# A change to a kernel

A Trainium2 kernel in Tile. Each change is traced through the code before it is run; then its result is given, and at the end why.

## The inputs

From the reference program:

~~~python
D_MODEL = 1024
BATCH = 1
SEQ = 256
DEPTH = 2
HEAD_DIM = 64
D_MIX = D_MODEL
POOL_WIDTH = D_MIX // 4
POOL_WINDOWS = (2, 4, 8, 16)
POOL_GROUP = POOL_WIDTH // len(POOL_WINDOWS)
MOBA_WIDTH = D_MIX // 4
MOBA_HEADS = MOBA_WIDTH // HEAD_DIM
MOBA_BLOCK = 256
MOBA_TOPK = 3
MOBA_QCHUNK = 32
DIL_WIDTH = D_MIX // 4
DIL_HEADS = DIL_WIDTH // HEAD_DIM
DILATIONS = ((128, 1), (512, 4), (2048, 16))
CONV_WIDTH = D_MIX - POOL_WIDTH - MOBA_WIDTH - DIL_WIDTH
CONV_KERNEL = 31
ROPE_THETA = 500000.0
ROPE_DIMS = HEAD_DIM // 4
D_FF = 2816
RMS_EPS = 1e-6
LN_EPS = 1e-5
NEG_INF = -1e30
OFF_POOL = 0
OFF_MOBA = OFF_POOL + POOL_WIDTH
OFF_DIL = OFF_MOBA + 3 * MOBA_WIDTH
OFF_CONV = OFF_DIL + 3 * DIL_WIDTH
D_IN = OFF_CONV + 2 * CONV_WIDTH
GRID_W = 64
CTX_LEN = 256
EPS = 1e-6
NEG_INF_2 = -1e30
MIX_WIDTH = D_MODEL
A_GROUPS = 4
A_CHUNK = 128
A_WIDTH = MIX_WIDTH // 2
A_GDIM = A_WIDTH // A_GROUPS
B_HEADS = 8
B_WIDTH = MIX_WIDTH - A_WIDTH
B_HDIM = B_WIDTH // B_HEADS
def setup_inputs(seed=0):
    out = dict(first_inputs(seed))
    for name, value in second_inputs(seed + 1).items():
        if name != "x":
            out[name + "_2"] = value
    return out
def setup_inputs(seed=0):
    import zlib
    import numpy as np
    out = dict(_drawn_inputs(seed))
    spreads = {}
    factors = {'conv_b': 6.396,
     'conv_ln_b': 8.0,
     'a_b_s_2': 3.235,
     'a_v_g_2': 5.624,
     'b_rpb_2': 6.343,
     'c_q_g_2': 8.0,
     'c_k_g_2': 8.0,
     'conv_b_2': 5.417}
    for name, (base, spread) in spreads.items():
        noise = np.random.default_rng([zlib.crc32(name.encode()), seed]).standard_normal(out[name].shape)
        drawn = base * np.exp(spread * noise) if base else spread * noise
        out[name] = __import__('jax').numpy.asarray(drawn.astype(out[name].dtype))
    for name, factor in factors.items():
        out[name] = (out[name] * factor).astype(out[name].dtype)
    return out
~~~

## The kernel

This version passes the check below. Parts that the changes do not touch are left out, as marked.

~~~python
import math
from contextlib import ExitStack
import numpy as np
import concourse.bass as bass
import concourse.tile as tile
from concourse import mybir
F32 = mybir.dt.float32
F32R = mybir.dt.float32r
I32 = mybir.dt.int32
AF = mybir.ActivationFunctionType
ALU = mybir.AluOpType
AX = mybir.AxisListType
PSUM = bass.MemoryType.PSUM
NOSYNC = mybir.DependencyInfo(mybir.DependencyClass.NoSync, mybir.DependencyReason.DATA)
D, DFF, S = 1024, 2816, 256
KD, KF = D // 128, DFF // 128
# ... lines 17 to 20 left out
def _const_tables():
    col = {}
    parts = []
    def put(name, arr):
        arr = np.asarray(arr, np.float32).reshape(128, -1)
        o = sum(p.shape[1] for p in parts)
        col[name] = (o, o + arr.shape[1])
        parts.append(arr)
    put("ident", np.eye(128))
# ... lines 30 to 36 left out
    w = np.stack([np.repeat(wnd[j], 64) for j in range(2)], axis=1).astype(np.float64)
# ... lines 38 to 47 left out
    return np.ascontiguousarray(np.concatenate(parts, axis=1)), col
# ... lines 49 to 55 left out
def _cols(v):
    v = np.asarray(v)
    return np.ascontiguousarray(v.reshape(-1, 128).T)
# ... lines 59 to 64 left out
def _layout(inputs):
    x = {n: np.asarray(v) for n, v in inputs.items()}
    a = {n: x[n] for n in _PLAIN}
    a["x"] = x["x"].reshape(S, D)
    a["ctx_2"] = x["ctx_2"].reshape(S, D)
    a["pos"] = x["positions"].reshape(2, 128).T
    for f in ("ffn1", "ffn2"):
        for n in ("gate", "up"):
            a[f"{f}_{n}"] = np.stack([_fm(w, 0, DFF) for w in x[f"{f}_{n}"]])
        a[f"{f}_down"] = np.stack([_tm(w, 0, D) for w in x[f"{f}_down"]])
    a["w_in_fm"] = np.stack([np.concatenate([_fm(w, 1792, 2304), _fm(w, 0, 256)]) for w in x["w_in"]])
    a["w_in_tm"] = np.stack([_tm(w, 256, 1792) for w in x["w_in"]])
    a["w_out"] = x["w_out"].reshape(2, 4, 2, 128, D).transpose(0, 1, 3, 2, 4)
# ... lines 78 to 80 left out
    a["w_out_ab"] = _tm(x["w_out_ab_2"][0], 0, D)
    a["w_qkv"] = _tm(x["w_qkv_c_2"][0], 0, 1536)
    a["w_out_c"] = _tm(x["w_out_c_2"][0], 0, D)
    a["w_up"] = np.stack([_fm(w, 0, 2 * DFF) for w in x["w_up_2"]])
    a["w_down"] = np.stack([_tm(w, 0, D) for w in x["w_down_2"]])
    col, parts = {}, []
    def put(name, arr):
        o = sum(p.shape[1] for p in parts)
        col[name] = (o, o + arr.shape[1])
        parts.append(arr)
    for n in ("ffn1_norm", "mix_norm", "ffn2_norm", "pool_scale", "conv_w", "conv_b", "conv_ln_g",
              "conv_ln_b", "a_v_g_2", "conv_w_2", "conv_b_2", "norm_g_2", "c_2", "c_ctx_2", "b_ada_2"):
# ... lines 93 to 100 left out
    return {n: np.ascontiguousarray(v) for n, v in a.items()}, col, ccol
_PLAIN = ["final_norm", "w_ada_2", "b_ada_2", "norm_g_2", "a_b_s_2", "c_q_g_2", "c_k_g_2"]
def build(tc, a, out, col, ccol, stop=99):
    nc = tc.nc
    V, A, P, T = nc.vector, nc.scalar, nc.gpsimd, nc.tensor
    with ExitStack() as ctx:
        _build(ctx, tc, nc, V, A, P, T, a, out, col, ccol, stop)
def _build(ctx, tc, nc, V, A, P, T, a, out, col, ccol, stop):
    def pool(name, bufs, space=None, stack=None, side=None):
        kw = dict(space=space) if space is not None else {}
        if side is not None:
            kw["side"] = side
        return (stack or ctx).enter_context(tc.tile_pool(name=name, bufs=bufs, reuse_waits="tile", **kw))
    const = pool("const", 1)
# ... lines 115 to 119 left out
    cst = const.tile([128, a["consts"].shape[1]], F32, name="cst")
    nc.sync.dma_start(cst, a["consts"])
    par = const.tile([128, a["params"].shape[1]], F32, name="par")
    nc.sync.dma_start(par, a["params"])
    def C(name):
        lo, hi = ccol[name]
        return cst[:, lo:hi]
    def pcol(name, i):
        lo, _ = col[name]
        return par[:, lo + i:lo + i + 1]
    ident = C("ident")
    def load_w(src, split=2):
        _, k, n = src.shape
        raw = wraw.tile([128, 2048], F32, name="raw")[:, :k * n].rearrange("p (k n) -> p k n", n=n)
        nc.sync.dma_start(raw, src)
        hi = whi.tile([128, 2048], F32R, name="hi")[:, :k * n].rearrange("p (k n) -> p k n", n=n)
        lo = wlo.tile([128, 2048], F32R, name="lo")[:, :k * n].rearrange("p (k n) -> p k n", n=n)
        step = -(-k // split)
        for k0 in range(0, k, step):
            s = slice(k0, min(k, k0 + step))
            A.activation(hi[:, s], raw[:, s], AF.Copy)
            V.tensor_tensor(lo[:, s], raw[:, s], hi[:, s].bitcast(F32), op=ALU.subtract)
        return hi, lo
    def mm3(ps, l, r, li, ri, start, stop):
        lh, ll = l[0][li], l[1][li]
        rh, rl = r[0][ri], r[1][ri]
        f = T.matmul(ps, lh, rh, start=start, stop=False, skip_group_check=True)
        T.matmul(ps, lh, rl, start=False, stop=False, skip_group_check=True)
        e = T.matmul(ps, ll, rh, start=False, stop=stop, skip_group_check=True)
# ... lines 149 to 151 left out
    def split(hi, lo, src, scale=None):
        A.activation(hi, src, AF.Copy)
        V.tensor_tensor(lo, src, hi.bitcast(F32), op=ALU.subtract)
    def rsqrt(v, n, root=1.0):
        y, t, w, z = (small.tile([128, n], F32, name=f"rs{i}", tag=f"rs{i}_{n}") for i in range(4))
        V.tensor_scalar(y.bitcast(I32), v.bitcast(I32), -0.5, float(0x5F3759DF), op0=ALU.mult, op1=ALU.add)
        V.tensor_tensor(t, y, y, op=ALU.mult)
        V.tensor_scalar(z, y, 0.375, None, op0=ALU.mult)
        V.tensor_tensor(t, t, v, op=ALU.mult)
        V.scalar_tensor_tensor(w, t, 10.0 / 3.0, t, op0=ALU.subtract, op1=ALU.mult)
        V.scalar_tensor_tensor(y, w, 5.0, z, op0=ALU.add, op1=ALU.mult)
        V.tensor_tensor(t, y, y, op=ALU.mult)
        V.tensor_scalar(z, y, -0.5 * root, None, op0=ALU.mult)
        V.tensor_tensor(t, t, v, op=ALU.mult)
        V.scalar_tensor_tensor(w, t, 3.0, z, op0=ALU.subtract, op1=ALU.mult)
        return w
    def rstd(ssum, n, count, eps):
        v = small.tile([128, n], F32, name="rv", tag=f"rv{n}")
        V.tensor_scalar(v, ssum, count * eps, None, op0=ALU.add)
        return rsqrt(v, n, math.sqrt(count))
    xs = res.tile([128, 2, D], F32, name="xs")
# ... lines 173 to 181 left out
    def rms_cols(ss, t0, nt):
        v = small.tile([128, nt], F32, name="ssv", tag=f"ssv{nt}")
        V.scalar_tensor_tensor(v, ss[:, t0:t0 + nt, 0], D * 1e-6, ss[:, t0:t0 + nt, 1],
                               op0=ALU.add, op1=ALU.add)
        return rsqrt(v, nt, math.sqrt(D))
    def prenorm1(gname, l, work, tp):
        ss = sumsq((0, 1), work)
        for k in range(0, KD, 2):
            ps = tp.tile([128, 2, 256], F32, name="xtp", tag="tp")
            for kk in range(2):
                for tt in range(2):
                    T.transpose(ps[:, kk, tt * 128:(tt + 1) * 128],
                                xs[:, tt, (k + kk) * 128:(k + kk + 1) * 128], ident)
            for kk in range(2):
                g = pcol(gname, l * KD + k + kk)
                hi, lo = xT[0][:, k + kk, :256], xT[1][:, k + kk, :256]
                A.activation(hi, ps[:, kk], AF.Copy, scale=g)
                V.scalar_tensor_tensor(lo, ps[:, kk], g, hi.bitcast(F32),
# ... lines 200 to 202 left out
        for tt in range(2):
            T.matmul(pr[:, tt * 128:(tt + 1) * 128], r[:, tt:tt + 1].to_broadcast([128, 128]), ident,
# ... lines 205 to 208 left out
    def fm_pair(mm, w, mcols, n, name):
        ps = mm.tile([128, 2, n], F32, name=name, tag="mm")
        last = None
        for j in range(2):
            for k in range(KD):
                f, e = mm3(ps[:, j], w, xT, (slice(None), k, slice(j * 128, (j + 1) * 128)),
                           (slice(None), k, slice(0, n)), k == 0, k == KD - 1)
# ... lines 216 to 218 left out
        return ps
    def ffn1(gname, wg, wu, wd, l):
        with ExitStack() as st:
            work = pool("fwork", 2, stack=st, side="right")
# ... lines 223 to 228 stand in the diff
            hT = [hp.tile([128, KF, 256], F32R, name=n) for n in ("hTh", "hTl")]
            for m in range(0, KF, 2):
                cg = load_w(wg[m // 2])
                cu = load_w(wu[m // 2])
                pg = fm_pair(mm, cg, m, 256, "pg")
                pu = fm_pair(mm, cu, m, 256, "pu")
                g = work.tile([128, 2, 256], F32, name="g")
                V.tensor_tensor(g, pg, rb[:, None, :].to_broadcast([128, 2, 256]), op=ALU.mult)
                A.activation(g, g, AF.Silu)
# ... lines 238 to 243 stand in the diff
                    k1 = min(KF, k0 + 4)
                    cd = load_w(wd[half][:, k0:k1])
                    for k in range(k0, k1):
# ... lines 247 to 255 stand in the diff
            pi = w.tile([128, 2], I32, name="pi")
            nc.sync.dma_start(pi, a["pos"])
            pf = w.tile([128, 2], F32, name="pf")
            V.tensor_copy(pf, pi)
# ... lines 260 to 264 left out
            V.tensor_scalar(kk, ang, 1.0 / TWO_PI, big, op0=ALU.mult, op1=ALU.add)
# ... lines 266 to 272 left out
            for c in left:
                V.scalar_tensor_tensor(ang, kk, -c, ang, op0=ALU.mult, op1=ALU.add)
            V.tensor_scalar(ang, ang, math.pi, -math.pi, op0=ALU.min, op1=ALU.max)
            sn = const.tile([128, 2, 8], F32, name="sn")
            A.activation(sn, ang, AF.Sin)
            V.scalar_tensor_tensor(ang, ang, -1.0, ang, op0=ALU.mult, op1=ALU.max)
            V.tensor_scalar(ang, ang, -1.0, math.pi / 2, op0=ALU.mult, op1=ALU.add)
            cs = const.tile([128, 2, 8], F32, name="cs")
            A.activation(cs, ang, AF.Sin)
        return cs, sn
    def bc_mid(ap, n):
        return ap[:, None, :].to_broadcast([128, n, ap.shape[-1]])
    def mixer1(l):
        w_fm, w_tm, w_out = a["w_in_fm"][l], a["w_in_tm"][l], a["w_out"][l]
        with ExitStack() as st:
            work = pool("mwork", 2, stack=st)
            keep = pool("mkeep", 1, stack=st)
            mm = pool("mmm", 4, PSUM, st)
            tp = pool("mtp", 3, PSUM, st)
            r, rb = prenorm1("mix_norm", l, work, tp)
            rb2 = rb[:, None, :].to_broadcast([128, 2, 256])
            mixT = [keep.tile([128, KD, 256], F32R, name=n) for n in ("mixh", "mixl")]
# ... lines 295 to 304 left out
            P.memset(hc[:, :, 0:30], 0.0)
            V.scalar_tensor_tensor(hc[:, :, 30:], gg, 1.0, ga, op0=ALU.add, op1=ALU.mult)
            yc = keep.tile([128, 2, 256], F32, name="yc")
            yp = keep.tile([128, 256], F32, name="yp")
            def tap(eng, dst, j, t, first):
# ... lines 310 to 312 left out
                else:
                    eng.scalar_tensor_tensor(dst, hc[:, j, t:t + 256], w, dst, op0=ALU.mult, op1=ALU.add)
            for t in range(NPOOL):
# ... lines 316 to 318 left out
                if t:
                    P.tensor_tensor(yp, yp, pr, op=ALU.add)
            todo = [(0, t) for t in range(31)] + [(1, t) for t in range(NPOOL, 31)]
            def taps(n):
                for _ in range(min(n, len(todo))):
# ... lines 324 to 330 stand in the diff
                    t1, t2 = v8[:, :, 0:8], v8[:, :, 8:16]
                    cb, sb = bc_mid(cs[:, tt], 8), bc_mid(sn[:, tt], 8)
                    rt = [work.tile([128, 8, 8], F32, name=f"rt{i}") for i in range(4)]
                    P.tensor_tensor(rt[0], t1, cb, op=ALU.mult)
                    P.tensor_tensor(rt[1], t2, sb, op=ALU.mult)
                    P.tensor_tensor(rt[2], t2, cb, op=ALU.mult)
                    P.tensor_tensor(rt[3], t1, sb, op=ALU.mult)
                    P.tensor_tensor(t1, rt[0], rt[1], op=ALU.subtract)
                    P.tensor_tensor(t2, rt[2], rt[3], op=ALU.add)
                    ps = tp.tile([128, 4, 128], F32, name="pqk", tag="tp")
                    for b in range(4):
                        T.transpose(ps[:, b], qkv[:, tt, qo + b * 128:qo + (b + 1) * 128], ident)
# ... lines 343 to 347 left out
                for grp in range(4):
                    qt, par = grp // 2, grp % 2
                    nk = 128 + 128 * qt
                    hs = slice(64 * par, 64 * par + 64)
                    ps = tp.tile([128, 2, nk], F32, name="ps", tag="tp")
                    for i in range(2):
                        T.matmul(ps[:, i], qkT[hs, i, qt * 128:qt * 128 + 128], qkT[hs, 2 + i, 0:nk],
                                 start=True, stop=True)
                    e = (e0, e1)[qt][:, 2 * par:2 * par + 2]
                    mk = mask[:, 0:128] if qt == 0 else mask[:, 128:384]
                    mc = slice(2 * grp, 2 * grp + 2)
                    V.scalar_tensor_tensor(e, ps, SCALE, bc_mid(mk, 2), op0=ALU.mult, op1=ALU.add)
                    V.reduce_max(mx[:, mc], e, axis=AX.X, negate=True)
                    for i in range(2):
                        c = mc.start + i
                        A.activation(e[:, i], e[:, i], AF.Exp, bias=mx[:, c:c + 1],
# ... lines 364 to 370 stand in the diff
                    ps = tp.tile([128, 4, 128], F32, name="ppt", tag="tp")
                    for h in range(4):
                        T.transpose(ps[:, h], src[:, h, ko:ko + 128], ident)
                    A.activation(dst, ps, AF.Copy)
                for j in range(2):
                    ps = tp.tile([128, 256], F32, name="pyv", tag="tp")
                    for s in range(2):
                        h, c = 2 * j + s, 2 * s + j
                        hs = slice(64 * s, 64 * s + 64)
                        T.matmul(ps[hs], qkv[:, 0, vo + h * 64:vo + h * 64 + 64], pt0[:, c], start=True,
                                 stop=False, skip_group_check=True)
                        T.matmul(ps[hs, 128:256], qkv[:, 1, vo + h * 64:vo + h * 64 + 64], pt1[:, c],
                                 start=False, stop=True, skip_group_check=True)
                    split(mixT[0][:, m0 + j], mixT[1][:, m0 + j], ps)
            qkv = keep.tile([128, 2, 1536], F32, name="qkv")
            for n in range(3):
                pq = [mm.tile([128, 512], F32, name="pq", tag="mm") for _ in range(2)]
                for k0 in (0, 4):
                    cw = load_w(w_tm[n][:, k0:k0 + 4])
                    for k in range(k0, k0 + 4):
                        for tt in range(2):
                            mm3(pq[tt], xT, cw, (slice(None), k, slice(tt * 128, tt * 128 + 128)),
                                (slice(None), k - k0), k == 0, k == KD - 1)
# ... lines 394 to 402 left out
            P.memset(up[:, :, 0:16], 0.0)
            V.tensor_tensor(up[:, :, 16:], pp, rb2, op=ALU.mult)
            s2 = work.tile([128, 2, 272], F32, name="s2", bufs=1)
            P.tensor_tensor(s2[:, :, 1:], up[:, :, 1:], up[:, :, :-1], op=ALU.add)
            s4 = work.tile([128, 2, 272], F32, name="s4", bufs=1)
            P.tensor_tensor(s4[:, :, 3:], s2[:, :, 3:], s2[:, :, 1:-2], op=ALU.add)
            s8 = work.tile([128, 272], F32, name="s8", bufs=1)
            P.tensor_tensor(s8[:, 7:], s4[:, 1, 7:], s4[:, 1, 3:-4], op=ALU.add)
            s16 = work.tile([128, 272], F32, name="s16", bufs=1)
            P.tensor_tensor(s16[:, 15:], s8[:, 15:], s8[:, 7:-8], op=ALU.add)
# ... lines 413 to 415 left out
            for j in range(2):
                for s in range(2):
                    hs = slice(64 * s, 64 * s + 64)
                    sv = sums[j][s]
                    e = work.tile([128, 16], F32, name="pe16")
                    P.tensor_tensor(e[hs], sv[:, 16:32], rc[hs, j], op=ALU.mult)
                    P.tensor_tensor(pl[hs, j, 0:16], e[hs], up[hs, j, 16:32], op=ALU.subtract)
                    V.scalar_tensor_tensor(pl[hs, j, 16:], sv[:, 32:], rw[hs, j:j + 1], up[hs, j, 32:],
                                           op0=ALU.mult, op1=ALU.subtract)
            for j in range(2):
                ps = tp.tile([128, 256], F32, name="pps", tag="tp")
                for s in range(2):
                    hs = slice(64 * s, 64 * s + 64)
                    T.matmul(ps[hs], poolw[hs, l, j, :], pl[hs, j, :], start=True, stop=True)
# ... lines 430 to 435 left out
            if NPOOL:
                V.tensor_tensor(yc[:, 1], yc[:, 1], yp, op=ALU.add)
            for j in range(2):
                A.activation(yc[:, j], yc[:, j], AF.Identity, scale=0.5, bias=pcol("conv_b", l * 2 + j))
            pm = tp.tile([128, 256], F32, name="pm", tag="tp")
            for j in range(2):
                T.matmul(pm, ones256, yc[:, j], start=j == 0, stop=j == 1)
# ... lines 443 to 447 left out
            for tt in range(2):
                for j in range(2):
                    T.matmul(pv[:, tt:tt + 1], sq[:, j, tt * 128:tt * 128 + 128], ones256[:, 0:1],
                             start=j == 0 and tt == 0, stop=j == 1, skip_group_check=True)
            rl = rstd(pv, 2, 1.0, 1e-5)
            prl = tp.tile([128, 256], F32, name="prl", tag="tp")
            for tt in range(2):
                T.matmul(prl[:, tt * 128:(tt + 1) * 128], rl[:, tt:tt + 1].to_broadcast([128, 128]),
                         ident, start=True, stop=True)
            for j in range(2):
                V.tensor_tensor(yc[:, j], yc[:, j], prl, op=ALU.mult)
                A.activation(yc[:, j], yc[:, j], AF.Identity, scale=pcol("conv_ln_g", l * 2 + j),
                             bias=pcol("conv_ln_b", l * 2 + j))
            th = work.tile([128, 2, 256], F32, name="th", tag="sq", bufs=1)
            A.activation(th, yc, AF.Tanh, scale=0.5)
            V.scalar_tensor_tensor(yc, th, 1.0, yc, op0=ALU.add, op1=ALU.mult)
# ... lines 464 to 466 left out
            po = [[mm.tile([128, 512], F32, name="po", tag="mm") for _ in range(2)] for _ in range(2)]
            order = (0, 6, 2, 4)
            for k0 in order:
                cw = load_w(w_out[k0 // 2])
                for k in (k0, k0 + 1):
                    for tt in range(2):
                        for half in range(2):
                            mm3(po[tt][half], mixT, cw, (slice(None), k, slice(tt * 128, tt * 128 + 128)),
                                (slice(None), k - k0, slice(half * 512, half * 512 + 512)),
                                k == order[0], k == order[-1] + 1)
            for half in range(2):
# ... lines 478 to 536 stand in the diff
    cs, sn = rope_tables()
    ones256 = const.tile([128, 128], F32, name="ones256")
    P.memset(ones256, 1.0 / 256)
    poolw = const.tile([128, 2, 2, 64], F32, name="poolw")
    nc.sync.dma_start(poolw, a["pool_w"])
    done = 0
    for l in range(2):
        for f in (lambda: ffn1("ffn1_norm", a["ffn1_gate"][l], a["ffn1_up"][l], a["ffn1_down"][l], l),
                  lambda: mixer1(l),
                  lambda: ffn1("ffn2_norm", a["ffn2_gate"][l], a["ffn2_up"][l], a["ffn2_down"][l], l)):
# ... lines 547 to 555 stand in the diff
        r = rms_cols(ss, 0, 2)
        for h in range(2):
            hs = slice(512 * h, 512 * h + 512)
            gB = work.tile([128, 512], F32, name="gB", tag="xv")
            nc.sync.dma_start(gB, row_bc(a["final_norm"][hs]))
            for tt in range(2):
                V.scalar_tensor_tensor(xs[:, tt, hs], xs[:, tt, hs], r[:, tt:tt + 1], gB,
                                       op0=ALU.mult, op1=ALU.mult)
    if stop <= 7:
# ... lines 565 to 571 stand in the diff
    nc.sync.dma_start(xc, a["ctx_2"].rearrange("(t p) d -> p t d", p=128))
# ... lines 573 to 582 stand in the diff
        res_ = []
        for s in range(ns):
            t = p.tile([128, D], F32, name=f"gt{s}", bufs=1)
            nc.sync.dma_start(t, row_bc(rows[i, s].rearrange("j n -> (j n)")))
            res_.append(t)
        return res_
    def prenorm2(s, acol, modc, vsh, work, tp):
# ... lines 590 to 597 left out
        for t in range(2):
            V.tensor_scalar(dg[:, t], ident, r[:, t:t + 1], None, op0=ALU.mult)
        cs_ = slice(256 * s, 256 * s + 256)
        for k in range(0, KD, 2):
            ps = tp.tile([128, 2, 256], F32, name="xtp", tag="tp")
            v = work.tile([128, 2, 256], F32, name="xv")
            for kk in range(2):
                for t in range(2):
                    T.matmul(ps[:, kk, t * 128:(t + 1) * 128], X(2 * s + t)[:, (k + kk) * 128:(k + kk + 1) * 128],
                             dg[:, t], start=True, stop=True)
                A.activation(v[:, kk], ps[:, kk], AF.Identity, scale=acol[:, k + kk, s:s + 1],
                             bias=modc[:, vsh, k + kk, s:s + 1])
            split(xT[0][:, k:k + 2, cs_], xT[1][:, k:k + 2, cs_], v)
    def post_evict(src, tt, half, gB, ysb, ss, work):
        junk = work.tile([128, 512], F32, name="junk")
        A.activation(junk, src, AF.Square, accum_out=ss[:, tt, half:half + 1])
        V.tensor_tensor(ysb[:, tt, half * 512:(half + 1) * 512], src,
                        gB[:, half * 512:(half + 1) * 512], op=ALU.mult)
    def post_apply(s, ysb, ss, dst=None):
        r = rms_cols(ss, 2 * s, 2)
        for half in range(2):
            hs = slice(half * 512, half * 512 + 512)
            for t in range(2):
                tt = 2 * s + t
                V.scalar_tensor_tensor(X(tt)[:, hs], ysb[:, tt, hs], r[:, t:t + 1],
                                       X(tt)[:, hs], op0=ALU.mult, op1=ALU.add)
                if dst is not None:
                    nc.sync.dma_start(dst[t * 128:(t + 1) * 128, hs], X(tt)[:, hs])
    def tm_proj(mm, lhs, w, tts, nk, name, tail=0):
        ps = [mm.tile([128, 512], F32, name=name, tag="mm") for _ in tts]
        def one(t, k, cw, k0):
            mm3(ps[t], lhs, cw, (slice(None), k, slice(tts[t] * 128, tts[t] * 128 + 128)),
                (slice(None), k - k0), k == 0, k == nk - 1)
# ... lines 631 to 644 left out
    def fm_wide(mm, w, j, name, streams=(0, 1)):
        ps = mm.tile([128, 512], F32, name=name, tag="mm")
        for s in streams if len(streams) == 1 else (None,):
            cs_ = slice(0, 512) if s is None else slice(256 * s, 256 * s + 256)
            for k in range(KD):
                mm3(ps[:, cs_], w, xT, (slice(None), k, slice(j * 128, (j + 1) * 128)),
                    (slice(None), k, cs_), k == 0, k == KD - 1)
        return ps
    def softmax_t(e, den, tp, pt, qs, nkt):
        V.reciprocal(den, den)
        V.tensor_scalar(e, e, den, None, op0=ALU.mult)
        ps = tp.tile([128, nkt, 128], F32, name="ppt", tag="tp")
        for b in range(nkt):
            T.transpose(ps[:, b], e[:, b * 128:(b + 1) * 128], ident)
        A.activation(pt[:, :, qs], ps, AF.Copy)
    def out_norm(l, ns, w_out, rows, lhs):
        with ExitStack() as st:
            work = pool("nwork", 2, stack=st)
            keep = pool("nkeep", 1, stack=st)
            mm = pool("nmm", 7, PSUM, st)
            ysb = keep.tile([128, 2 * ns, D], F32, name="ysb")
            gt = gate_rows(rows, 0, ns, keep)
            ss = small.tile([128, 4, 2], F32, name="ss")
            for s in range(ns):
                tts = (2 * s, 2 * s + 1)
                for half in range(2):
                    po = tm_proj(mm, lhs, w_out[half], tts, KD, "po", tail=8 * half)
# ... lines 672 to 674 left out
    def mixer_even(l, modc, rows):
# ... lines 676 to 678 left out
        with ExitStack() as st:
            keep = pool("ekeep", 1, stack=st)
            qT = keep.tile([128, 4, 512], F32, name="qT")
            kT = keep.tile([128, 4, 512], F32, name="kT")
            vb = keep.tile([128, 4, 512], F32, name="vb")
            with ExitStack() as st2:
                work = pool("ework", 2, stack=st2)
# ... lines 686 to 692 stand in the diff
                vn = gm.tile([128, 4, 512], F32, name="vn")
                pv = tm_proj(mm, xT, w_tm[0], (2, 3, 0, 1), KD, "pva", tail=8)
                st6 = small.tile([128, 4, 6], F32, name="st6")
                mv = small.tile([128, 4, 2], F32, name="mv")
# ... lines 697 to 704 left out
                u = gm.tile([128, 4, 512], F32, name="u")
                for base, dst, fn in ((0, u, AF.Gelu_apprx_tanh), (2, qT, AF.Copy), (4, kT, AF.Copy)):
                    for c in range(2):
                        cw = load_w(w_fm[base + c])
# ... lines 709 to 719 stand in the diff
                nc.sync.dma_start(bsB.rearrange("p g i -> p (g i)"),
                                  row_bc(a["a_b_s_2"][l // 2].rearrange("g i -> (g i)")))
                for g in range(4):
                    ps = tp.tile([128, 4, 128], F32, name="psg", tag="tp")
                    for tt in tts:
                        T.matmul(ps[:, tt], vn[:, tt, g * 128:(g + 1) * 128], wst[:, g], start=True, stop=True)
                    ya = work.tile([128, 4, 128], F32, name="ya", tag="junk")
                    V.scalar_tensor_tensor(ya, ps, pcol("a_v_g_2", g), bc_mid(bsB[:, g], 4),
                                           op0=ALU.mult, op1=ALU.add)
# ... lines 729 to 731 left out
            with ExitStack() as st2:
                work = pool("ework2", 2, stack=st2)
                sp = pool("esp", 3, PSUM, st2)
                tp = pool("etp2", 2, PSUM, st2)
                pyp = pool("epy", 2, PSUM, st2)
                for i in range(4):
                    py = [pyp.tile([128, 256], F32, name="pyb") for _ in range(2)]
                    for s in range(2):
                        h = 2 * i + s
                        hs = slice(64 * s, 64 * s + 64)
# ... lines 742 to 744 left out
                        for qt in range(2):
                            qs = slice(qt * 128, qt * 128 + 128)
                            ps = sp.tile([128, 512], F32, name="psx", tag="s")
                            T.matmul(ps, qT[hs, i, qs], kT[hs, i, :], start=True, stop=True)
                            e = work.tile([128, 512], F32, name="ex", bufs=4)
                            V.scalar_tensor_tensor(e[:, :256], ps[:, :256], SCALE, rp[:, qt], op0=ALU.mult,
                                                   op1=ALU.add)
                            A.activation(e[:, 256:], ps[:, 256:], AF.Copy, scale=SCALE)
                            mx = small.tile([128, 1], F32, name="mx1", bufs=8)
                            den = small.tile([128, 1], F32, name="den1", bufs=8)
                            V.reduce_max(mx, e, axis=AX.X, negate=True)
                            A.activation(e, e, AF.Exp, bias=mx, accum_out=den)
                            softmax_t(e, den, tp, ptx, qs, 4)
# ... lines 758 to 764 stand in the diff
                            T.matmul(ps, qT[hs, i, 256 + qt * 128:384 + qt * 128], kT[hs, i, 256:],
                                     start=True, stop=True)
                            mx = small.tile([128, 1], F32, name="mx1", bufs=8)
                            den = small.tile([128, 1], F32, name="den1", bufs=8)
                            V.reduce_max(mx, ps, axis=AX.X, negate=True)
                            V.tensor_scalar(mx, mx, SCALE, None, op0=ALU.mult)
                            e = work.tile([128, 256], F32, name="ec", bufs=4)
                            A.activation(e, ps, AF.Exp, bias=mx, scale=SCALE, accum_out=den)
                            softmax_t(e, den, tp, ptc, slice(qt * 128, qt * 128 + 128), 2)
# ... lines 774 to 784 stand in the diff
        A.activation(dst, ps, AF.Identity, scale=w[1], bias=pcol("conv_b_2", l * 2 * KF + m))
        p3 = ps.rearrange("p (s t) -> p s t", s=nseg)
        d3 = dst.rearrange("p (s t) -> p s t", s=nseg)
        V.scalar_tensor_tensor(d3[:, :, 1:], p3[:, :, :-1], w[0], d3[:, :, 1:], op0=ALU.mult, op1=ALU.add)
        V.scalar_tensor_tensor(d3[:, :, :-1], p3[:, :, 1:], w[2], d3[:, :, :-1], op0=ALU.mult, op1=ALU.add)
    def conv_ffn(l, ns, modc, rows, dst=None):
        w_up, w_down = a["w_up"][l], a["w_down"][l]
        n = 256 * ns
        groups = ((0, 8), (8, 16), (16, 22)) if ns == 2 else ((0, KF),)
        with ExitStack() as st:
            work = pool("cwork", 2, stack=st, side="right")
# ... lines 796 to 802 stand in the diff
            ysb = keep.tile([128, 2 * ns, D], F32, name="ysb")
            ss = small.tile([128, 4, 2], F32, name="ss")
            gmax = max(g1 - g0 for g0, g1 in groups)
            hT = [keep.tile([128, gmax, n], F32R, name=nm) for nm in ("chh", "chl")]
            def act(pa, pg, ms, hi, lo, nseg, cs_):
                shape = [128, len(pa), 256 * nseg]
                ta = work.tile([128, 512], F32, name="ta")[:, :shape[1] * shape[2]]
                tg = work.tile([128, 512], F32, name="tg")[:, :shape[1] * shape[2]]
                ta, tg = (t.rearrange("p (j t) -> p j t", j=shape[1]) for t in (ta, tg))
# ... lines 812 to 814 left out
                A.activation(tg, tg, AF.Silu)
                V.tensor_tensor(ta, ta, tg, op=ALU.mult)
                split(hi, lo, ta)
            for g0, g1 in groups:
                for m in range(g0, g1, 2):
                    ca = load_w(w_up[m // 2])
                    cg = load_w(w_up[(KF + m) // 2])
                    hs = slice(m - g0, m - g0 + 2)
                    if ns == 1:
                        pa = fm_pair(mm, ca, m, 256, "pa")
                        pg = fm_pair(mm, cg, m, 256, "pg")
                        act([pa[:, 0], pa[:, 1]], [pg[:, 0], pg[:, 1]], (m, m + 1), hT[0][:, hs],
                            hT[1][:, hs], 1, None)
                        continue
                    for streams in (((0,), (1,)) if m == 0 else ((0, 1),)):
                        cs_ = slice(256 * streams[0], 256 * streams[-1] + 256)
# ... lines 831 to 836 left out
                for ttg in (((0, 1), (2, 3)) if last and ns == 2 else (tuple(range(2 * ns)),)):
                    for half in range(2):
                        hs = slice(half * 512, half * 512 + 512)
                        py = tm_proj(mm, hT, w_down[half][:, g0:g1], ttg, g1 - g0, "pyd",
                                     tail=6 if last and half else 0)
                        for t, tt in enumerate(ttg):
                            yv = ysb[:, tt, hs]
# ... lines 844 to 847 left out
                            else:
                                V.tensor_tensor(yv, py[t], yv, op=ALU.add)
# ... lines 850 to 853 left out
    def mixer_odd(l, modc, rows):
        w_qkv, w_out = a["w_qkv"], a["w_out_c"]
        mixT = xT
        with ExitStack() as st:
            keep = pool("okeep", 1, stack=st)
# ... lines 859 to 861 left out
            st2 = ExitStack()
            work = pool("owork", 2, stack=st2)
            kp = pool("okp", 1, stack=st2)
            mm = pool("omm", 5, PSUM, st2)
            tp = pool("otp", 3, PSUM, st2)
            gq = kp.tile([128, 2, 64], F32, name="gq")
            nc.sync.dma_start(gq[:, 0], row_bc(a["c_q_g_2"][l // 2]))
            nc.sync.dma_start(gq[:, 1], row_bc(a["c_k_g_2"][l // 2]))
            axc, axs = (C(n).rearrange("p (t d) -> p t d", t=2) for n in ("axc", "axs"))
            tab = kp.tile([128, 2, 2, 4, 32], F32, name="tab")
            for w in range(2):
# ... lines 873 to 879 stand in the diff
            ssx = [small.tile([128, 2, 8], F32, name=f"ssx{c}") for c in range(2)]
            rq = []
            kr = kp.tile([128, 4, 256], F32, name="kr")
            qr = kp.tile([128, 2, D], F32, name="qr")
            def head_sumsq(src, dst, nh):
                sq = work.tile([128, nh, 64], F32, name="sq", tag=f"sq{nh}")
                A.activation(sq.rearrange("p h d -> p (h d)"), src, AF.Square)
                V.reduce_sum(dst, sq, axis=AX.X)
            def rope(src, tb, nh):
                t = [work.tile([128, nh, 32], F32, name=f"rp{i}", tag=f"rp{i}_{nh}") for i in range(4)]
                for i, o in enumerate((0, 32, 0, 32)):
                    V.tensor_tensor(t[i], src[:, :, o:o + 32], bc_mid(tb[:, i], nh), op=ALU.mult)
                return t
            def q_part(c):
                pq = tm_proj(mm, xT, w_qkv[c], (0, 1), KD, "pq")
                for tt in range(2):
# ... lines 896 to 898 left out
                    for i, (o, op) in enumerate(((0, ALU.subtract), (32, ALU.add))):
                        P.tensor_tensor(d4[:, :, :, o:o + 32],
# ... lines 901 to 903 left out
                    for b in range(4):
                        T.transpose(ps[:, b], qr[:, tt, c * 512 + b * 128:c * 512 + (b + 1) * 128], ident)
                    A.activation(qT[:, c * 4:c * 4 + 4, tt * 128:(tt + 1) * 128], ps, AF.Copy)
                r = rstd(ssx[c].rearrange("p t h -> p (t h)"), 16, 64, 1e-6)
                rs = small.tile([128, 16], F32, name=f"rq{c}")
                V.tensor_scalar(rs, r, SCALE, None, op0=ALU.mult)
                rq.append(rs.rearrange("p (t h) -> p t h", t=2))
            q_part(0)
            pk = tm_proj(mm, xT, w_qkv[2], (0, 1, 2, 3), KD, "pkv", tail=8)
# ... lines 913 to 917 left out
            for tt in range(4):
                k3 = kr[:, tt].rearrange("p (h d) -> p h d", d=64)
                V.tensor_tensor(k3, k3, rk[:, tt, :, None].to_broadcast([128, 4, 64]), op=ALU.mult)
                if tt < 2:
                    t = rope(k3, tab[:, 1, tt], 4)
                    V.tensor_tensor(k3[:, :, 0:32], t[0], t[1], op=ALU.subtract)
                    V.tensor_tensor(k3[:, :, 32:64], t[2], t[3], op=ALU.add)
# ... lines 925 to 927 left out
                for b in range(2):
                    T.transpose(ps[:, b], kr[:, tt, b * 128:(b + 1) * 128], ident)
                A.activation(kT[:, :, tt * 128:(tt + 1) * 128], ps, AF.Copy)
            q_part(1)
            st2.close()
            work = pool("owork2", 2, stack=st)
            sp = pool("osp", 3, PSUM, st)
            tp = pool("otp2", 3, PSUM, st)
            pyp = pool("opy", 2, PSUM, st)
            for i in range(8):
                py = pyp.tile([128, 256], F32, name="pyo")
                for s in range(2):
                    h = 2 * i + s
                    g = h // 4
                    j, par = (h // 8) * 4 + h % 4, g % 2
                    hs = slice(64 * par, 64 * par + 64)
                    pt = work.tile([128, 4, 256], F32, name="pto", bufs=3)
                    for qt in range(2):
                        qs = slice(qt * 128, qt * 128 + 128)
                        ps = sp.tile([128, 512], F32, name="pso")
                        T.matmul(ps, qT[hs, j, qs], kT[hs, g // 2, :], start=True, stop=True)
# ... lines 949 to 954 left out
                        A.activation(e, ps, AF.Exp, bias=mx, scale=sc, accum_out=den)
                        softmax_t(e, den, tp, pt, qs, 4)
                    for kt in range(4):
                        T.matmul(py[64 * s:64 * s + 64], vv[:, kt, g * 64:g * 64 + 64], pt[:, kt],
                                 start=kt == 0, stop=kt == 3, skip_group_check=True)
# ... lines 960 to 966 stand in the diff
        mixer_odd(1, *mods[1])
    if stop >= 11:
        conv_ffn(1, 1, *mods[1], dst=out)
    else:
        nc.sync.dma_start(out.rearrange("(t p) d -> p t d", p=128), xs)
def kernel(**inputs):
    import concourse.bacc as bacc
    from concourse.bass_utils import run_bass_kernel_spmd
    arrays, col, ccol = _layout(inputs)
    nc = bacc.Bacc("TRN2", target_bir_lowering=False, num_devices=1)
    aps = {n: nc.dram_tensor(f"in_{n}", v.shape, mybir.dt.from_np(v.dtype), kind="ExternalInput").ap()
           for n, v in arrays.items()}
    out = nc.dram_tensor("out_0", (S, D), F32, kind="ExternalOutput").ap()
    with tile.TileContext(nc) as tc:
        build(tc, aps, out, col, ccol)
    r = run_bass_kernel_spmd(nc, [{f"in_{n}": v for n, v in arrays.items()}], core_ids=[0])
    return r.results[0]["out_0"].reshape(1, S, D)
~~~

## The check

Each version is built for the chip and then run in the instruction-level simulator with its race detector on. The run must end, and the outputs must be finite and agree with the reference within bounds. A version can fail by a data race, a semaphore race, a deadlock, NaN or inf, wrong values, a read of memory that it has not written, or a refusal by the build. The simulator fills memory that was never written with NaN and refuses most reads of bytes that still belong to an earlier tile. Tile gives a tile its slot at its first write; tiles of one tag take their slots in the order in which the code first writes them, while other ready work may be reordered; a deadlock over slots is found when the kernel is built. The race detector takes semaphore waits and drains, with what follows from them, as order. Queue order serves between TensorE's matmuls and transposes, except in the row-tile case below; on another engine it does not order a compute instruction's write after an earlier compute instruction's read, whatever the distance. It also counts as data races, when nothing orders them, two engines on one PSUM bank and 32-partition quadrant, reads included; two matmuls from different row tiles of one tiling mode into one bank and quadrant; and two Pool instructions in which different Q7 cores both read or both write the same 16 partitions, the cores being counted from each operand's start partition. A wait on an engine's compute instruction covers its earlier compute instructions. Most reads of SBUF or PSUM bytes last written under another tensor's name are refused, padding included.

## Change 1, to the kernel above

~~~diff
--- before.py
+++ after.py
@@ -223,6 +223,9 @@
             hp = pool("fh", 1, stack=st, side="right")
             mm = pool("fmm", 5, PSUM, st)
             tp = pool("ftp", 2, PSUM, st)
+            ap = (pool("adaw", 3, stack=st, side="right"), pool("adab", 1, stack=st, side="right"),
+                  pool("adap", 1, PSUM, st))
+            side_work = (step for l_, v in [todo_ada.pop(0) for _ in range(3)] for step in ada(ap, l_, v))
             r, rb = prenorm1(gname, l, work, tp)
             rh = small.tile([128, 2], F32, name="rh")
             V.tensor_scalar(rh, r, 0.5, None, op0=ALU.mult)
@@ -238,6 +241,7 @@
                 h = work.tile([128, 2, 256], F32, name="h")
                 V.tensor_tensor(h, pu, g, op=ALU.mult)
                 split(hT[0][:, m:m + 2], hT[1][:, m:m + 2], h)
+                next(side_work, None)
             for half in range(2):
                 py = [mm.tile([128, 512], F32, name="py", tag="mm") for _ in range(2)]
                 for k0 in range(0, KF, 4):
@@ -247,9 +251,12 @@
                         for tt in range(2):
                             mm3(py[tt], hT, cd, (slice(None), k, slice(tt * 128, tt * 128 + 128)),
                                 (slice(None), k - k0), k == 0, k == KF - 1)
+                    next(side_work, None)
                 for tt in range(2):
                     xv = xs[:, tt, half * 512:(half + 1) * 512]
                     V.scalar_tensor_tensor(xv, py[tt], rh[:, tt:tt + 1], xv, op0=ALU.mult, op1=ALU.add)
+            for _ in side_work:
+                pass
     def rope_tables():
         with ExitStack() as st:
             w = pool("rwork", 1, stack=st)
@@ -324,7 +331,6 @@
                     j, t = todo.pop(0)
                     tap(V, yc[:, j], j, t, t == (0, NPOOL)[j])
             def attention(qo, vo, mask, m0):
-                fill(3)
                 qkT = keep.tile([128, 4, 256], F32, name="qkT", bufs=2)
                 for tt in range(2):
                     v8 = qkv[:, tt, qo:qo + 512].rearrange("p (h d) -> p h d", d=64)
@@ -364,7 +370,6 @@
                                      accum_out=den[:, c:c + 1])
                     V.reciprocal(den[:, mc], den[:, mc])
                     V.tensor_tensor(e, e, den[:, mc, None].to_broadcast([128, 2, nk]), op=ALU.mult)
-                fill(3)
                 pt0 = work.tile([128, 4, 256], F32, name="pt0", bufs=1)
                 pt1 = work.tile([128, 4, 128], F32, name="pt1", bufs=1)
                 for src, ko, dst in ((e0, 0, pt0[:, :, 0:128]), (e1, 0, pt0[:, :, 128:256]), (e1, 128, pt1)):
@@ -478,59 +483,62 @@
                 for tt in range(2):
                     xv = xs[:, tt, half * 512:(half + 1) * 512]
                     V.tensor_tensor(xv, xv, po[tt][half], op=ALU.add)
-    def row_bc(src):
-        return src.rearrange("(o d) -> o d", o=1).to_broadcast([128, src.shape[0]])
+    def row_bc(src, n=128):
+        return src.rearrange("(o d) -> o d", o=1).to_broadcast([n, src.shape[0]])
     scr = ctx.enter_context(tc.tile_pool(name="scr", bufs=1, space=bass.MemoryType.DRAM))
-    sc_c = const.tile([128, KD, 32], F32, name="sc_c")
+    sc_c = const.tile([128, 2, KD], F32, name="sc_c")
     for s, n in enumerate(("c_2", "c_ctx_2")):
         lo, hi = col[n]
-        A.activation(sc_c[:, :, s::2], par[:, lo:hi][:, :, None].to_broadcast([128, KD, 16]), AF.Silu)
-    ada_stack = ExitStack()
-    adaw = pool("adaw", 2, stack=ada_stack, side="right")
-    adab = pool("adab", 1, stack=ada_stack, side="right")
-    adap = pool("adap", 1, PSUM, ada_stack, side="right")
+        A.activation(sc_c[:, s], par[:, lo:hi], AF.Silu)
+    pick = const.tile([128, 2, 32], F32, name="pick")
+    P.memset(pick, 0.0)
+    for s in range(2):
+        P.memset(pick[:, s, s:s + 1], 1.0)
+    ones1 = pick[:, 0, 0:1]
     mods = [(const.tile([128, 6, KD, 2], F32, name=f"modc{l}"),
              scr.tile([2, 2, 2, 512], F32, name=f"rows{l}")) for l in range(2)]
-    def ada(l):
+    def ada(pools, l, v):
+        adaw, adab, adap = pools
         modc, rows = mods[l]
-        bias = adab.tile([128, 3, 512], F32, name="abias")
-        bsrc = a["b_ada_2"][l].rearrange("(g j n) -> j g n", g=3, j=4)
-        gp = adab.tile([128, 512], F32, name="agp")
-        for j in range(4):
-            nc.sync.dma_start(bias[32 * j:32 * j + 32], bsrc[j:j + 1].to_broadcast([32, 3, 512]))
-            src = a["norm_g_2"][l, 1 + 2 * (j // 2), (j % 2) * 512:(j % 2) * 512 + 512]
-            nc.sync.dma_start(gp[32 * j:32 * j + 32],
-                              src.rearrange("(o d) -> o d", o=1).to_broadcast([32, 512]))
-        for g in range(3):
-            ps = adap.tile([128, 512], F32, name="pada", tag="ada")
-            for k in range(KD):
-                raw = adaw.tile([128, 2048], F32, name="adaraw")
-                nc.sync.dma_start(raw, a["w_ada_2"][l][k * 128:(k + 1) * 128, g * 2048:(g + 1) * 2048])
-                for j in range(4):
-                    T.matmul(ps[32 * j:32 * j + 32], sc_c[:, k, :], raw[:, j * 512:(j + 1) * 512],
-                             start=k == 0, stop=k == KD - 1, skip_group_check=True,
-                             tile_position=(0, 32 * j))
-                if k < KD - 1:
-                    yield
-            V.tensor_tensor(bias[:, g], ps, bias[:, g], op=ALU.add)
-            pt = adap.tile([128, 4, 2, 2, 32], F32, name="padt", tag="ada")
-            for b in range(4):
-                T.transpose(pt[:, b].rearrange("p a b c -> p (a b c)"), bias[:, g, b * 128:(b + 1) * 128], ident)
-            for b in range(4):
-                V.tensor_copy(modc[:, 2 * g:2 * g + 2, b:KD:4, :], pt[:, b, :, :, 0:2])
-            if g > 0:
-                hs = slice(64 * (g - 1), 64 * g)
-                V.tensor_tensor(bias[hs, g], bias[hs, g], gp[hs], op=ALU.mult)
-                for jj in range(2):
-                    p0 = 64 * (g - 1) + 32 * jj
-                    nc.sync.dma_start(rows[g - 1, :, jj, :], bias[p0:p0 + 2, g, :])
-            yield
-    steps = ada(0), ada(1)
-    ada_on = [0]
-    def fill(n):
-        for _ in range(n):
-            if ada_on[0] < 2 and next(steps[ada_on[0]], True):
-                break
+        ns = 2 if l == 0 or v < 2 else 1
+        acc = [adab.tile([128, 1024], F32, name=f"aacc{s}") for s in range(ns)]
+        for k in range(KD):
+            raw = adaw.tile([128, 1024], F32, name="adaraw")
+            nc.sync.dma_start(raw, a["w_ada_2"][l][k * 128:(k + 1) * 128, v * 1024:(v + 1) * 1024])
+            for s in range(ns):
+                if k == 0:
+                    V.tensor_scalar(acc[s], raw, sc_c[:, s, k:k + 1], None, op0=ALU.mult)
+                else:
+                    V.scalar_tensor_tensor(acc[s], raw, sc_c[:, s, k:k + 1], acc[s], op0=ALU.mult,
+                                           op1=ALU.add)
+            if k < KD - 1:
+                yield
+        if v % 3 < 2:
+            ps = adap.tile([128, KD, 2], F32, name="pac", tag="ada")
+            for s in range(ns):
+                for k in range(KD):
+                    T.matmul(ps[:, k, s:s + 1], acc[s][:, k * 128:(k + 1) * 128], ones1, start=True, stop=True)
+            lo = col["b_ada_2"][0] + (l * 6 + v) * KD
+            V.tensor_tensor(modc[:, v, :, 0:ns], ps[:, :, 0:ns],
+                            par[:, lo:lo + KD, None].to_broadcast([128, KD, ns]), op=ALU.add)
+        else:
+            i = v // 3
+            br = adab.tile([64, 512], F32, name="abr")
+            gp = adab.tile([64, 512], F32, name="agp")
+            ps = adap.tile([64, 512], F32, name="par_", tag="ada")
+            for j in range(2):
+                rs, hs = slice(32 * j, 32 * j + 32), slice(512 * j, 512 * j + 512)
+                nc.sync.dma_start(br[rs], row_bc(a["b_ada_2"][l, v * D + 512 * j:v * D + 512 * j + 512], 32))
+                nc.sync.dma_start(gp[rs], row_bc(a["norm_g_2"][l, 1 + 2 * i, hs], 32))
+                for s in range(ns):
+                    T.matmul(ps[rs], pick[:, s], acc[s][:, hs], start=s == 0, stop=s == ns - 1,
+                             skip_group_check=True, tile_position=(0, 32 * j))
+            V.tensor_tensor(br, ps, br, op=ALU.add)
+            V.tensor_tensor(br, br, gp, op=ALU.mult)
+            for j in range(2):
+                nc.sync.dma_start(rows[i, :, j, :], br[32 * j:32 * j + 2, :])
+        yield
+    todo_ada = [(l, v) for l in range(2) for v in range(6)]
     b1 = ExitStack()
     xtp1 = pool("xt1", 1, stack=b1)
     xT = [xtp1.tile([128, KD, 256], F32R, name=n) for n in ("xTh", "xTl")]
@@ -547,9 +555,6 @@
             if done < stop:
                 f()
             done += 1
-    for _ in steps[0]:
-        pass
-    ada_on[0] = 1
     b1.close()
     def final_norm1(work):
         ss = sumsq((0, 1), work)
@@ -565,7 +570,6 @@
         with ExitStack() as st:
             final_norm1(pool("nw", 1, stack=st))
         nc.sync.dma_start(out.rearrange("(t p) d -> p t d", p=128), xs[:, 0:2, :])
-        ada_stack.close()
         return
     b2 = pool("b2", 1)
     xc = b2.tile([128, 2, D], F32, name="xc")
@@ -573,10 +577,11 @@
     xT = [b2.tile([128, KD, 512], F32R, name=n) for n in ("xTh2", "xTl2")]
     def X(tt):
         return xs[:, tt] if tt < 2 else xc[:, tt - 2]
-    def scale_cols(modc, v, l, gi):
+    def scale_cols(modc, v, l, gi, ns):
         t = small.tile([128, KD, 2], F32, name="acol")
         lo = col["norm_g_2"][0] + (l * 4 + gi) * KD
-        V.scalar_tensor_tensor(t, modc[:, v], 1.0, par[:, lo:lo + KD, None].to_broadcast([128, KD, 2]),
+        V.scalar_tensor_tensor(t[:, :, 0:ns], modc[:, v, :, 0:ns], 1.0,
+                               par[:, lo:lo + KD, None].to_broadcast([128, KD, ns]),
                                op0=ALU.add, op1=ALU.mult)
         return t
     def gate_rows(rows, i, ns, p):
@@ -686,7 +691,7 @@
                 gm = pool("egm", 1, stack=st2)
                 mm = pool("emm", 5, PSUM, st2)
                 tp = pool("etp", 2, PSUM, st2)
-                acol = scale_cols(modc, 1, l, 0)
+                acol = scale_cols(modc, 1, l, 0, 2)
                 prenorm2(1, acol, modc, 0, work, tp)
                 final_norm1(work)
                 prenorm2(0, acol, modc, 0, work, tp)
@@ -709,11 +714,9 @@
                         for j in range(2):
                             ps = fm_wide(mm, cw, j, "pfm")
                             A.activation(dst[:, 2 * c + j], ps, fn)
-                        fill(1)
                 pv = tm_proj(mm, xT, w_tm[1], tts, KD, "pvb")
                 for tt in tts:
                     A.activation(vb[:, tt], pv[tt], AF.Copy)
-                fill(1)
                 wst = gm.tile([128, 4, 128], F32, name="wst")
                 nc.sync.dma_start(wst, a["a_w_s_t"])
                 bsB = gm.tile([128, 4, 128], F32, name="bsB")
@@ -758,7 +761,6 @@
                         for kt in range(4):
                             T.matmul(py[0][hs], vb[:, kt, h * 64:h * 64 + 64], ptx[:, kt], start=kt == 0,
                                      stop=kt == 3, skip_group_check=True)
-                        fill(2)
                         ptc = work.tile([128, 2, 256], F32, name="ptc")
                         for qt in range(2):
                             ps = sp.tile([128, 256], F32, name="psc", tag="s")
@@ -774,11 +776,9 @@
                         for kt in range(2):
                             T.matmul(py[1][hs], vb[:, 2 + kt, h * 64:h * 64 + 64], ptc[:, kt], start=kt == 0,
                                      stop=kt == 1, skip_group_check=True)
-                        fill(1)
                     for j in range(2):
                         cs_ = slice(256 * j, 256 * j + 256)
                         split(mixT[0][:, 4 + i, cs_], mixT[1][:, 4 + i, cs_], py[j])
-                fill(99)
         out_norm(l, 2, w_out, rows, mixT)
     def conv_taps(ps, m, l, dst, nseg):
         w = [pcol("conv_w_2", (l * 3 + t) * 2 * KF + m) for t in range(3)]
@@ -796,7 +796,7 @@
             keep = pool("ckeep", 1, stack=st, side="right")
             mm = pool("cmm", 6, PSUM, st)
             tp = pool("ctp", 2, PSUM, st)
-            acol = scale_cols(modc, 4, l, 2)
+            acol = scale_cols(modc, 4, l, 2, ns)
             for s in range(ns):
                 prenorm2(s, acol, modc, 3, work, tp)
             gt = gate_rows(rows, 1, ns, keep)
@@ -873,7 +873,7 @@
                 for tt in range(2):
                     for i, (src, o) in enumerate(((axc, 0), (axs, 32), (axs, 0), (axc, 32))):
                         P.tensor_tensor(tab[:, w, tt, i], src[:, tt], gq[:, w, o:o + 32], op=ALU.mult)
-            acol = scale_cols(modc, 1, l, 0)
+            acol = scale_cols(modc, 1, l, 0, 2)
             for s in range(2):
                 prenorm2(s, acol, modc, 0, work, tp)
             ssk = small.tile([128, 4, 4], F32, name="ssk")
@@ -960,7 +960,6 @@
                 split(mixT[0][:, i, :256], mixT[1][:, i, :256], py)
         out_norm(l, 1, w_out, rows, mixT)
     mixer_even(0, *mods[0])
-    ada_stack.close()
     if stop >= 9:
         conv_ffn(0, 2, *mods[0])
     if stop >= 10:
~~~

### Trace

1. Inventory, in diff order.
 - ffn1: opens `adaw` (3 bufs) and `adab` (1) on the right and `adap` (1 PSUM bank), and builds a generator over three `(l, v)` pairs.
 - ffn1 loops: `next(side_work, None)` after each gate/up pair and each down chunk, then a drain loop.
 - mixer1 attention: two `fill(3)` removed.
 - `row_bc` gains `n`. `sc_c` becomes [128,2,8]; `pick` [128,2,32] and `ones1` are new; `ada` is rewritten per `(l, v)`; `todo_ada` holds 12 pairs.
 - The `steps[0]` drain and both `ada_stack.close()` calls go.
 - `scale_cols` gains `ns`, with three call sites changed; the five `fill` calls in mixer_even go.

2. Python order. `todo_ada`, `ada`, `row_bc` and `mods` are bound after `ffn1` is defined, but before the `for l in range(2)` loop calls it. The outermost iterable of a generator expression, `[todo_ada.pop(0) for _ in range(3)]`, is evaluated when the generator is made. Four ffn1 calls pop 4*3 = 12 pairs, which is the list's length: (0,0..2), (0,3..5), (1,0..2), (1,3..5). No pop meets an empty list.

3. Trip count. One `ada` yields 7 times for k = 0..6, then once at the end: 8. Three make 24. The first loop makes KF/2 = 11 calls. Each half has k0 = 0,4,...,20, six trips, so 12. The total is 23, and `for _ in side_work: pass` finishes the 24th step inside the `with`, while the pools are open. Nothing is left pending at the close.

4. Space. Is there room? The old right-side pools held 2*8192 = 16384 B of `adaraw`, 6144 B of `abias` and 2048 B of `agp`: 24576 B. The new ones hold 3*4096 = 12288 B, two `aacc` of 4096 B, and `abr` and `agp` of 2048 B each: 24576 B. That is equal, in the same phase. `sc_c` falls from 1024 to 64 B and `pick` adds 256 B. PSUM in ffn1 is 5+2+1 = 8 banks, as before with the persistent `adap`; mixer1 drops to 7. The right-side pools open after `fh` and the ExitStack closes them in reverse, so the stack discipline holds.

5. The vector accumulation. At k = 0, `V.tensor_scalar(acc[s], raw, sc_c[:, s, k:k+1], ...)` writes all 1024 columns; k = 1..7 add. The scalar for partition p is silu(c[k*128+p]), and `raw` row p is row k*128+p of `w_ada_2`, columns v*1024 onward. So summing `acc[s]` over partitions gives the whole product. All operands are SBUF fp32 starting at partition 0, which avoids the Trainium skill's VectorE hazard of two SBUF inputs in different quadrants.

6. `pick` and `ones1`. `P.memset(pick, 0.0)` covers the tile, then `pick[:, 0, 0]` and `pick[:, 1, 1]` become 1.0. Could the two overlapping Pool writes race? Both start at partition 0 and span 128, so each Q7 core rewrites only its own 16 partitions, and Tile tracks the overlap. `ones1` is `pick[:, 0, 0:1]`, a column of 128 ones.

7. Column branch, v = 0, 1, 3, 4. `T.matmul(ps[:, k, s:s+1], acc[s][:, k*128:...], ones1, start=True, stop=True)` has a 128x128 stationary operand and one moving column, like the passing `ones256[:, 0:1]` use. The result at partition p is element k*128+p of the modulation. Each `start` clears the whole bank's bits; does that lose the previous columns? The Trainium skill's PSUM page says that only bits are cleared, not data, and no later matmul adds to an earlier column. The sixteen values survive.

8. Its bias. `lo = col["b_ada_2"][0] + (l*6+v)*KD` assumes `b_ada_2` is packed 128 per column in flat order. The name is in the printed list with `norm_g_2`, which is read by the same formula, `(l*4+gi)*KD`. The `put` body is left out, so the packing is not directly visible. The last index used, l = 1, v = 4, ends at column 88 of 96.

9. Row branch, v = 2 and 5. For j = 0, 1, `ps[rs]` lies in quadrant j with `tile_position=(0, 32 * j)`, matching the output's start partition. At s = 0 `start` is set and `pick[:, 0]` puts the sum for stream 0 in row 0 of the quadrant and zeros elsewhere; at s = 1 row 1 gains stream 1. Both matmuls use the full 128 rows, so there are no different row tiles in a bank. The clear at j = 1 covers only its own quadrant. `br` and `gp` receive 32+32 partitions by DMA, so all 64 rows read by `V.tensor_tensor(br, ps, br)` are written. The result (m+b)*g goes to `rows[i, :, j, :]` from rows 32j and 32j+1, as streams 0 and 1.

10. Meaning of the six pieces. The old code sent g = 1, j = 0..1 (columns 2048..3071, v = 2) with norm row 1 to `rows[0]`, and g = 2, j = 2..3 (columns 5120..6143, v = 5) with norm row 3 to `rows[1]`. The new code has i = v//3 = 0 or 1 and norm row 1+2i: the same.

11. Unwritten parts. `modc[:, 2]` and `modc[:, 5]` are no longer written. The printed readers are v = 1 and 4 in `scale_cols`, and `vsh` = 0 and 3 in `prenorm2`; none names 2 or 5. For l = 1, v ≥ 2, ns = 1, so stream 1 of v = 3, 4 is empty. `conv_ffn(1, 1, ...)` calls `scale_cols(..., ns)` with ns = 1 and loops s = 0 only. `mixer_odd` uses both streams of v = 0, 1, which have ns = 2. In the ns = 1 row branch, row 1 of `ps` is a written zero, so `rows[i, 1]` is finite.

12. Slots and waits. `adaraw` rotates over three slots, each released by the last VectorE reader of its k, which precedes the refill in code. The next `ada`'s `aacc0` waits on the matmuls of the finished one; the "ada" bank waits on its VectorE evacuation; `abr` is used once per ffn1. Every release comes from earlier code, including across yields, because the three generators run in sequence. No cycle forms.

13. Removed parts. The `fill` calls carried no waits needed by others: every `mods` read is tracked by Tile, and all twelve pieces are issued before `mixer_even`. `rows` is a DRAM tile, so the `gate_rows` DMA follows the tracked write; completion, not queue order, is what Tile waits on.

14. Weighing. No step ended in a fault. The riskiest new access is the partly written `modc[:, 3..4, :, 1]` for l = 1, closed by `par[:, lo:lo + KD, None].to_broadcast([128, KD, ns])` beside `modc[:, v, :, 0:ns]` with ns = 1. The remaining doubt is the unseen packing of `b_ada_2`. A pass is forecast.

Verdict before the run: it passes the check (chance of passing: 87 in 100).

### Result

The version passed the check.

## Why change 1 passed

A near version read memory that it had not written, or went out of bounds:

~~~text
RuntimeError: Attempt to read data for sbuf tensor modc1_90 (id: 12) accessed memory that's partially uninitialized
~~~

From that version to this one:

~~~diff
--- before.py
+++ after.py
@@ -578,8 +578,9 @@
     def X(tt):
         return xs[:, tt] if tt < 2 else xc[:, tt - 2]
-    def scale_cols(modc, v, l, gi):
+    def scale_cols(modc, v, l, gi, ns):
         t = small.tile([128, KD, 2], F32, name="acol")
         lo = col["norm_g_2"][0] + (l * 4 + gi) * KD
-        V.scalar_tensor_tensor(t, modc[:, v], 1.0, par[:, lo:lo + KD, None].to_broadcast([128, KD, 2]),
+        V.scalar_tensor_tensor(t[:, :, 0:ns], modc[:, v, :, 0:ns], 1.0,
+                               par[:, lo:lo + KD, None].to_broadcast([128, KD, ns]),
                                op0=ALU.add, op1=ALU.mult)
         return t
@@ -691,5 +692,5 @@
                 mm = pool("emm", 5, PSUM, st2)
                 tp = pool("etp", 2, PSUM, st2)
-                acol = scale_cols(modc, 1, l, 0)
+                acol = scale_cols(modc, 1, l, 0, 2)
                 prenorm2(1, acol, modc, 0, work, tp)
                 final_norm1(work)
@@ -796,5 +797,5 @@
             mm = pool("cmm", 6, PSUM, st)
             tp = pool("ctp", 2, PSUM, st)
-            acol = scale_cols(modc, 4, l, 2)
+            acol = scale_cols(modc, 4, l, 2, ns)
             for s in range(ns):
                 prenorm2(s, acol, modc, 3, work, tp)
@@ -873,5 +874,5 @@
                     for i, (src, o) in enumerate(((axc, 0), (axs, 32), (axs, 0), (axc, 32))):
                         P.tensor_tensor(tab[:, w, tt, i], src[:, tt], gq[:, w, o:o + 32], op=ALU.mult)
-            acol = scale_cols(modc, 1, l, 0)
+            acol = scale_cols(modc, 1, l, 0, 2)
             for s in range(2):
                 prenorm2(s, acol, modc, 0, work, tp)
~~~

The weakest place is the partly written `modc` of layer 1. `ns = 2 if l == 0 or v < 2 else 1` makes `ada` compute one stream for l = 1, v = 3 and 4, so `V.tensor_tensor(modc[:, v, :, 0:ns], ...)` leaves column 1 of those pieces unwritten.

The reader of v = 4 is `scale_cols(modc, 4, l, 2, ns)` in `conv_ffn`, called for layer 1 as `conv_ffn(1, 1, ...)`. It reads `modc[:, v, :, 0:ns]` with ns = 1 and writes `t[:, :, 0:ns]`; `prenorm2` then runs for s = 0 only and takes `acol[:, k + kk, s:s + 1]` and `modc[:, vsh, k + kk, s:s + 1]`. `mixer_odd` passes 2, but reads v = 0 and 1, which have both streams.

The near version read `modc[:, v]` whole. Its message names `modc1_90` as "partially uninitialized". The message does not name the instruction, but the differing lines touch only `scale_cols` and its calls, and for layer 1 its v = 1 read is fully written and still takes both streams. That leaves the v = 4 read in the layer-1 `conv_ffn`. In the kernel before the change the whole read was safe because `ada` copied both streams, `pt[:, b, :, :, 0:2]`.

The rule, that most reads of never-written bytes are refused, this VectorE read among them, comes from the check and the message.

The trace in hindsight. Step 11 decided it: it paired the stream count in `ada` with each reader, and step 14 named the same access as the riskiest. One statement in step 8 is false: the body of `put` in `_layout` is printed; what is left out is the body of the loop over the names, which calls it. Recounted: 4*3 = 12 pops, 8 yields per piece, 24 steps against 11 + 12 = 23 calls, 24576 B on both sides, 5 + 2 + 1 = 8 banks, and the last bias column read is (1*6+4)*8 + 7 = 87, counted from 0 within the 2*6*8 = 96 of `b_ada_2`.

Step 8's doubt rested on that left-out loop body, which packs `b_ada_2`; the pass settles that the packing gives values within bounds. Step 12's slot argument is settled for the build and simulator; a chip run is not run.

To carry over. When a producer is narrowed to write only some streams of a shared tile, check every reader's slice for each layer and piece, including helpers that read the whole row for convenience.
